# A change to a kernel

A Trainium2 kernel in raw Bass. Each change is traced through the code before it is run; then its result is given, and at the end why.

## The inputs

From the reference program:

~~~python
D_MODEL = 2048
BATCH = 1
SEQ = 256
DEPTH = 1
CHUNK = 64
EPS = 1e-6
M_HEADS = 4
M_DV = 256
M_DQK = 128
M_WIDTH = M_HEADS * M_DV
M_QK_WIDTH = M_HEADS * M_DQK
C_WIDTH = 1024
C_GROUPS = 8
C_KERNEL = 3
D_FF = 5504
F_KERNEL = 3
SPLIT_SIZES = (M_QK_WIDTH, M_QK_WIDTH, M_WIDTH, M_WIDTH, M_HEADS, M_HEADS,
               C_WIDTH, C_WIDTH, C_WIDTH, D_MODEL, D_MODEL)
IN_WIDTH = sum(SPLIT_SIZES)
F_GATE_OFFSET = 2 * M_QK_WIDTH + 2 * M_WIDTH + M_HEADS
DEPTH_2 = 2
N_MIXERS = 2
NORM_EPS = 1e-6
GLA_HEADS = 4
GLA_QK = D_MODEL // 2
GLA_V = D_MODEL
GLA_DK = GLA_QK // GLA_HEADS
GLA_DV = GLA_V // GLA_HEADS
GLA_GATE_RANK = 16
GLA_GATE_TAU = 16.0
GLA_CHUNK = 64
GLA_IN = 2 * GLA_QK + 2 * GLA_V + GLA_GATE_RANK
MLA_HEADS = 16
MLA_Q_RANK = 512
MLA_KV_RANK = 512
MLA_NOPE = 128
MLA_ROPE = 64
MLA_V = 128
MLA_WIDTH = MLA_HEADS * MLA_V
MLA_IN = MLA_Q_RANK + MLA_KV_RANK + MLA_ROPE + MLA_WIDTH
ROPE_THETA = 10000.0
Q_BLOCK = 128
_drawn_inputs = setup_inputs
def setup_inputs(seed=0):
    out = dict(first_inputs(seed))
    for name, value in second_inputs(seed + 1).items():
        if name != "x":
            out[name + "_2"] = value
    return out
def setup_inputs(seed=0):
    import zlib
    import numpy as np
    out = dict(_drawn_inputs(seed))
    spreads = {}
    factors = {'mlstm_head_g': 4.639, 'norm_ffn_g': 2.7, 'ffn_conv_b': 2.699}
    for name, (base, spread) in spreads.items():
        noise = np.random.default_rng([zlib.crc32(name.encode()), seed]).standard_normal(out[name].shape)
        drawn = base * np.exp(spread * noise) if base else spread * noise
        out[name] = __import__('jax').numpy.asarray(drawn.astype(out[name].dtype))
    for name, factor in factors.items():
        out[name] = (out[name] * factor).astype(out[name].dtype)
    return out
~~~

## The kernel

This version passes the check below. Parts that the changes do not touch are left out, as marked.

~~~python
from contextlib import ExitStack
import concourse.bass as bass
from concourse import mybir
P = 128
T = 256
D = 2048
KT = D // P
CHUNK = 64
PI = 3.14159265358979
PI_INSIDE = 3.1415925
EPS = 1e-6
M_HEADS, M_DV, M_DQK = 4, 256, 128
# ... lines 13 to 15 left out
G_HEADS, G_DK, G_DV, G_RANK, G_TAU = 4, 256, 512, 16, 16.0
A_HEADS, A_RANK, A_NOPE, A_ROPE, A_V = 16, 512, 128, 64, 128
# ... lines 18 to 24 left out
PHASES = [
# ... lines 26 to 32 left out
    ("gla", G_HEADS, 24, 4, 4, 1),
# ... lines 34 to 40 left out
PARAMS = [
    ("g_mix", KT), ("g_ffn", KT), ("g_out", KT), ("g_pre0", KT), ("g_post0", KT), ("g_pre1", KT),
    ("g_post1", KT), ("b_gate", 1), ("b_mix", M_HEADS * 10), ("b_merge", 2 * KT), ("g_head", 8),
    ("w_conv", 3 * C_TILES), ("w_ffn", 8 * F_TILES), ("g_gla", G_DV // P), ("g_latent", 8),
# ... lines 45 to 47 left out
def program(nc, x_in, stream_in, params_in, v_bias_in, gk2_in, positions_in, out):
# ... lines 49 to 68 left out
    with ctx:
        def sb(name, shape, dt=fp32):
            return ctx.enter_context(nc.sbuf_tensor(name, shape, dt))
        def sem(name):
            return ctx.enter_context(nc.semaphore(name))
# ... lines 74 to 85 left out
        normed_at = -(-nc.sbuf_base // 32) * 32
        normed = sb("normed", [P, 4, T])
        square_at = nc.sbuf_base
# ... lines 89 to 100 left out
        rcol = sb("rcol", [P, 2])
# ... lines 102 to 108 left out
        class Arena:
            def __init__(self, at):
                self.at = at
            def place(self, name, shape, dt=fp32):
                n = 4
                for s in shape[1:]:
                    n *= s
                t = nc.alloc_sbuf_tensor_at(name, shape, dt, offset=self.at)
                self.at += -(-n // 32) * 32
                assert self.at <= arena_end, (name, self.at - arena_end)
                return t
        a = Arena(arena_start)
# ... lines 121 to 132 left out
        a = Arena(mixer_temps)
# ... lines 134 to 175 left out
        squares_all = Arena(arena_start).place("squares_all", [P, KT, T])
        a = Arena(arena_start)
        f_hi = a.place("f_hi", [P, F_TILES, T], fp32r)
        f_lo = a.place("f_lo", [P, F_TILES, T], fp32r)
        f_pre = a.place("f_pre", [P, 2, T])
        f_gate = a.place("f_gate", [P, T])
        f_val_at = a.at
        f_val = a.place("f_val", [P, T])
        f_silu = a.place("f_silu", [P, T])
        f_act = a.place("f_act", [P, T])
        fsum_hi = Arena(f_val_at).place("fsum_hi", [P, T], fp32r)
        fsum_lo = Arena(f_val_at + 4 * T).place("fsum_lo", [P, T], fp32r)
        square_g = a.place("square_g", [P, 2, T])
        sumsq_g = a.place("sumsq_g", [P, T])
        eps_tile = a.place("eps_tile", [P, P])
        a = Arena(arena_start)
        og_hi = a.place("og_hi", [P, KT, T], fp32r)
        og_lo = a.place("og_lo", [P, KT, T], fp32r)
        y_at = a.at
        y = a.place("y", [P, KT, T])
        restart = a.place("restart", [P, 2, T])
        gcum = a.place("gcum", [P, G_HEADS, 2, T])
        g_log = Arena(arena_start).place("g_log", [P, G_HEADS, 2 * T])
        to_end = a.place("to_end", [P, 2, T])
        e_pos = a.place("e_pos", [P, 2, T])
        e_neg = a.place("e_neg", [P, 2, T])
        e_end = a.place("e_end", [P, 2, T])
        q_e = a.place("q_e", [P, 2, T])
        q_x = a.place("q_x", [P, 2, 2 * CHUNK])
        q_y = a.place("q_y", [P, 2, CHUNK])
# ... lines 206 to 215 stand in the diff
        log_a = a.place("log_a", [P, G_HEADS, 2 * T])
        rank_rows = a.place("rank_rows", [32, T])
        a = Arena((arena_end - 4 * T) // 32 * 32)
        out_rstd = a.place("out_rstd", [P, T])
        a = Arena(y_at + 4 * G_HEADS * 2 * T + 4 * T)
        gk2 = a.place("gk2", [G_RANK + 1, G_HEADS * G_DK])
        rank_low = a.place("rank_low", [G_RANK, T])
        rank_sum = a.place("rank_sum", [G_RANK, T])
        a = Arena(y_at)
        o_sg = a.place("o_sg", [P, 4, T])
        o_sum2 = a.place("o_sum2", [P, 2, T])
        o_sum = a.place("o_sum", [P, T])
        o_std = a.place("o_std", [P, T])
        o_rstd = a.place("o_rstd", [P, T])
        o_norm = a.place("o_norm", [P, 4, T])
        osum_hi = a.place("osum_hi", [P, T], fp32r)
        osum_lo = a.place("osum_lo", [P, T], fp32r)
        a = Arena(arena_start)
        mo_hi = a.place("mo_hi", [P, KT, T], fp32r)
        key_at = a.at
        mo_lo = a.place("mo_lo", [P, KT, T], fp32r)
        key_raw = Arena(key_at).place("key_raw", [P, 2, KT, P])
        y2_at = a.at
        y2 = a.place("y2", [P, KT, T])
        c_hi = a.place("c_hi", [P, 2 * A_TILES, T], fp32r)
        c_lo = a.place("c_lo", [P, 2 * A_TILES, T], fp32r)
        kr_m = a.place("kr_m", [P, 2, T])
        causal = a.place("causal", [P, 3 * P])
        rope_t = a.place("rope_t", [P, 4, T])
        key_w = Arena(a.at).place("key_w", [P, KT, P], fp32r)
# ... lines 246 to 248 left out
        kr = Arena(a.at).place("kr", [P, 2, T])
# ... lines 250 to 256 left out
        a = Arena(y2_at)
        latent = a.place("latent", [P, 2 * A_TILES, T])
        l_square = a.place("l_square", [P, 2 * A_TILES, T])
        a = Arena(y2_at)
# ... lines 261 to 265 left out
        a = Arena(square_at)
        pos_i = a.place("pos_i", [P, T], i32)
        ang = a.place("ang", [P, T])
        turns_i = Arena(square_at).place("turns_i", [P, T], i32)
        turns = Arena(sumsq_at).place("turns", [P, T])
        a = Arena(normed_at)
        red = a.place("red", [P, 2, T])
        wrap = a.place("wrap", [P, 2, T])
        a = Arena(normed_at)
# ... lines 275 to 295 left out
        tok = [pb("tok0"), pb("tok1")]
# ... lines 297 to 316 left out
        rcol_ready = sem("rcol_ready")
# ... lines 318 to 374 left out
        hstd_ready = sem("hstd_ready")
        hm_ready = used_sem("hm_ready")
        hmhi_ready = sem("hmhi_ready")
        hmlo_ready = used_sem("hmlo_ready")
        h_normed = sem("h_normed")
        ychi_ready = sem("ychi_ready")
        yclo_ready = used_sem("yclo_ready")
        merged_ready = used_sem("merged_ready")
        mghi_ready = sem("mghi_ready")
        mglo_ready = used_sem("mglo_ready")
        ftap_ready = sem("ftap_ready")
        fsilu_ready = used_sem("fsilu_ready")
        fact_ready = used_sem("fact_ready")
        fhi_ready = sem("fhi_ready")
        flo_ready = used_sem("flo_ready")
        rope_ready = sem("rope_ready")
        rope_red = sem("rope_red")
        gk_ready = sem("gk_ready")
        gk_taken = sem("gk_taken")
        glog_ready = sem("glog_ready")
        gcum_ready = sem("gcum_ready")
        restart_ready = sem("restart_ready")
        rank_ones = sem("rank_ones")
        rank_ready = sem("rank_ready")
        at_init = sem("at_init")
        qe_ready = used_sem("qe_ready")
        qx_ready = used_sem("qx_ready")
        kk_ready = used_sem("kk_ready")
        decays_ready = used_sem("decays_ready")
# ... lines 404 to 409 stand in the diff
        osum_ready = sem("osum_ready")
        ostat_ready = sem("ostat_ready")
        ostd_ready = sem("ostd_ready")
        fsumhi_ready = sem("fsumhi_ready")
        fsumlo_ready = sem("fsumlo_ready")
        osumhi_ready = sem("osumhi_ready")
        osumlo_ready = used_sem("osumlo_ready")
        og_ready = used_sem("og_ready")
        oghi_ready = sem("oghi_ready")
        oglo_ready = used_sem("oglo_ready")
        oglo_ready_dve = used_sem("oglo_ready_dve")
        cnormed_ready = sem("cnormed_ready")
        chi_ready = sem("chi_ready")
        c_ready = sem("c_ready")
        krm_zero = sem("krm_zero")
        krm_ready = sem("krm_ready")
        causal_ready = sem("causal_ready")
        qrope_ready = used_sem("qrope_ready")
        qprod_ready = sem("qprod_ready")
        logits_ready = sem("logits_ready")
        neg_ready = sem("neg_ready")
        exp_ready = used_sem("exp_ready")
        inv_ready = sem("inv_ready")
        probs_ready = sem("probs_ready")
        ptp_ready = sem("ptp_ready")
        ptr_ready = used_sem("ptr_ready")
        apv_ready = sem("apv_ready")
        aout_ready = used_sem("aout_ready")
# ... lines 438 to 543 left out
        def _(pe):
# ... lines 545 to 574 left out
            def token_tiles(name, i, j, units, per_unit, width, hi, lo, k0=0, between=None):
# ... lines 576 to 579 left out
                for n in range(units):
# ... lines 581 to 583 left out
                    for c in range(per_unit):
                        k = n * per_unit + c
                        wc = slice(c * width, (c + 1) * width)
                        for t in range(2):
                            tt = slice(t * P, (t + 1) * P)
                            o = tok[t][:, 0:width]
# ... lines 590 to 663 left out
            def weighted_values(i):
# ... lines 665 to 668 left out
                for v in range(2):
                    o = att[1][:, v * T:(v + 1) * T]
                    vv = slice(v * P, (v + 1) * P)
                    nc.tensor.matmul(o[:, 0:P], vm[:, 0, vv], early[:, 0:P], start=True, stop=True)
                    nc.tensor.matmul(o[:, P:T], vm[:, 0, vv], early[:, P:T], start=True, stop=False)
                    nc.tensor.matmul(o[:, P:T], vm[:, 1, vv], late, start=False, stop=True)
# ... lines 675 to 763 left out
            def scale_column():
                pe.wait_ge(rstd_ready, NORM["pre0"] + 1)
                pe.wait_ge(tok_taken, FREE + 2 * count(3, "gla", 0, 0))
                for t in range(2):
                    last = nc.tensor.matmul(tok[0][:, t:t + 1], rstd[0:1, t * P:(t + 1) * P], ones[0:1, 0:1],
# ... lines 769 to 783 left out
            def gla(i):
                first = isinstance(i, int)
                for n in range(4):
                    feature_tile("gla", i, 2 * n, n % 2, n // 2, n_hi, n_lo,
                                 between=gate_columns if first and n == 1 else None)
                if first:
                    pe.wait_ge(rcol_ready, 1)
                token_tiles("gla", i, 8, 8, 2, G_DV, n_hi, n_lo)
                pe.wait_ge(gk_taken, G_HEADS)
                pe.wait_ge(qx_ready, FREE + 4 * i + 4)
                pe.wait_ge(kk_ready, FREE + 2 * i + 2)
                for kc in range(4):
                    part = slice(CHUNK * (kc % 2), CHUNK * (kc % 2 + 1))
                    col = T * (kc // 2)
                    src = slice(CHUNK * kc, CHUNK * (kc + 1))
                    nxt = slice(CHUNK * (kc + 1), CHUNK * (kc + 2))
                    jobs = [(k_e, src, q_e, src, CHUNK * kc)]
                    if kc < 3:
                        jobs.append((k_l, src, q_e, nxt, CHUNK * (kc + 1)))
                    if kc == 0:
                        jobs.append((k_l, src, q_x, slice(0, 2 * CHUNK), 2 * CHUNK))
                    if kc == 1:
                        jobs.append((k_l, src, q_y, slice(0, CHUNK), 3 * CHUNK))
                    for keys, ks, queries, qs, at in jobs:
                        width = qs.stop - qs.start
                        for dk in range(2):
                            last = nc.tensor.matmul(att[0][part, col + at:col + at + width],
                                                    keys[:, dk, ks], queries[:, dk, qs],
# ... lines 812 to 824 stand in the diff
                pe.wait_ge(osumlo_ready, FREE + i + 1)
                split_sum(osum_hi, osum_lo).then_inc(ostat_ready, 1)
                feature_tile("gla", i, 22, 1, 3, n_hi, n_lo)
            gla(0)
            with pe.Fori(1, G_HEADS) as i:
                gla(i)
            def part_tile(o, s, ks, hi, lo, first=False, last=False):
                for k in ks:
                    ins = tile(o, s, k % 8, hi, lo, k, first and k == ks[0], last and k == ks[-1])
                return ins
            def glaout_heads(lo_k, hi_k):
                for k in range(lo_k, hi_k, 4):
                    pe.wait_ge(oglo_ready, FREE + k // 4 + 1)
                    pe.wait_ge(oglo_ready_dve, FREE + k // 4 + 1)
            glaout_heads(0, 12)
            first_out = bank(0, "glaout", 0, 0)[:, 0:T]
            part_tile(first_out, unit("glaout", 0, 0), range(0, 8), og_hi, og_lo, first=True).then_inc(unit_done, 1)
            late_slot = unit("glaout", 0, 1)
            part_tile(first_out, late_slot, range(8, 12), og_hi, og_lo)
            second_out = bank(1, "glaout", 0, 0)[:, 0:T]
            part_tile(second_out, unit("glaout", 0, 2), range(0, 8), og_hi, og_lo, first=True)
            glaout_heads(12, 16)
            part_tile(first_out, late_slot, range(12, 16), og_hi, og_lo, last=True).then_inc(unit_done, 2)
            part_tile(second_out, unit("glaout", 0, 3), range(8, 16), og_hi, og_lo, last=True).then_inc(unit_done, 1)
            with pe.Fori(1, KT // 2) as i:
                for m in range(2):
                    feature_tile("glaout", i, 2 * m, m, 0, og_hi, og_lo)
            norm_sum("post0")
# ... lines 853 to 855 left out
            queries = [o[:, 0:T] for o in (acc[0], tok[0], tok[1], acc[1])]
# ... lines 857 to 956 left out
            def outputs(i, n):
# ... lines 958 to 960 left out
                vv = slice(n * A_V, (n + 1) * A_V)
                nc.tensor.matmul(o[:, 0:P], va[:, 0, vv], probs_t[:, n % 2, 0:P], start=True, stop=True)
                nc.tensor.matmul(o[:, P:T], va[:, 0, vv], probs_t[:, n % 2, P:T], start=True, stop=False)
                nc.tensor.matmul(o[:, P:T], va[:, 1, vv], probs_t[:, n % 2, T:3 * P], start=False, stop=True)\
# ... lines 965 to 1008 left out
        def _(act):
# ... lines 1010 to 1013 left out
            def high(u, s, use, pad=False):
# ... lines 1015 to 1017 left out
                if isinstance(u, int) and u in NARROW_UNITS:
                    nc.scalar.activation(low_columns(w_hi, s), low_columns(raw, s), ACT.Copy).then_inc(hi_ready, 1)
                elif pad:
                    nc.scalar.activation(w_hi[:, s, 0:P], raw[:, s, 0:P], ACT.Copy).then_inc(hi_ready, 1)
                else:
                    nc.scalar.activation(w_hi[:, s, :], raw[:, s, :], ACT.Copy).then_inc(hi_ready, 1)
            def unit_is_done(name, i, j):
                act.wait_ge(unit_done, unit_of(name, i, j)[0] + 1)
            def one_square(n, i, m, source, gain=None):
                act.wait_ge(sq_added, FREE + 2 * i + max(POOLED[n] * KT + m - 1, 0))
                ins = nc.scalar.activation(square[:, m, :], source, ACT.Square)
                if gain is not None:
                    ins = nc.scalar.activation(square_g[:, m, :], source, ACT.Square, scale=gain)
                ins.then_inc(sq_ready, 1)
            def norm_std(n, total=att[3][:, 0:T], bias=eps_col[:, :]):
                act.wait_ge(stat_ready, STAT[n] + 1)
                nc.scalar.activation(std[:, :], total, ACT.Sqrt, bias=bias, scale=1.0 / D)\
                    .then_inc(std_ready, 1)
            def column_root(at, columns, scale, bias):
                return nc.scalar.activation(std_c[:, at:at + columns], att[3][:, at:at + columns], ACT.Sqrt,
                                            bias=bias, scale=scale)
# ... lines 1039 to 1041 left out
            nc.scalar.activation(ones_r[:, :], ones[:, :], ACT.Copy)
            nc.scalar.activation(zeros_r[:, :], ones[:, :], ACT.Copy, scale=0.0)
            act.wait_ge(loaded, 16)
            def first_high(k):
                if k % 4 == 0:
                    act.wait_ge(x_loaded[k // 4], 16)
                nc.scalar.activation(n_hi[:, k, :], x[:, k, :], ACT.Identity,
                                     scale=pcols("g_mix")[:, k:k + 1]).then_inc(xhi_ready, 1)
# ... lines 1050 to 1052 left out
            for k in range(KT):
                if k == 2:
                    act.wait_ge(raw_ready[0], 16)
                    nc.scalar.activation(low_columns(w_hi, 0), low_columns(raw, 0), ACT.Copy).then_inc(hi_ready, 1)
                if k == 6:
                    act.wait_ge(raw_ready[1], 16)
                    nc.scalar.activation(w_hi[:, 1, :], raw[:, 1, :], ACT.Copy).then_inc(hi_ready, 1)
# ... lines 1060 to 1067 left out
            def gate_rows():
                act.wait_ge(gates_taken, 2)
                nc.scalar.activation(i_row[0:32, :], i_row[0:32, :], ACT.Identity,
                                     bias=pcols("b_gate")[0:32, :]).then_inc(row_pre, 1)
                chain.link(nc.scalar.activation(f_row[32:64, :], f_row[32:64, :], ACT.Identity,
                                                bias=pcols("b_gate")[32:64, :]))
                chain.link(nc.scalar.activation(f_abs[32:64, :], f_row[32:64, :], ACT.Abs))
            def gate_logs_of_rows():
                chain.link(nc.scalar.activation(f_exp[32:64, :], f_abs[32:64, :], ACT.Exp, scale=-1.0))
                nc.scalar.activation(f_log[32:64, :], f_exp[32:64, :], ACT.Ln, bias=1.0).then_inc(row_log, 1)
            def mix(i):
                first = isinstance(i, int)
                late = LATE if first else 0
                for j in range(24):
                    if j == (12 if first else 5):
                        act.wait_ge(h_ready, FREE + i)
                        act.wait_ge(bcast_ready, i + 1)
                        nc.scalar.activation(a_col[:, :], att[2][:, 0:2], ACT.Copy).then_inc(a_col_ready, 1)
                        act.wait_ge(a_col_ready, i + 1)
                        nc.scalar.activation(decay[:, 0:2, :].rearrange("p b t -> p (b t)"),
                                             att[1][:, 0:T], ACT.Exp, scale=-1.0, bias=a_col[:, 0:1])
                        nc.scalar.activation(decay[:, 2, :], att[1][:, P:T], ACT.Exp, scale=-1.0,
                                             bias=a_col[:, 1:2])
                        nc.scalar.activation(floor[:, :], att[1][:, T:2 * T], ACT.Exp, scale=-1.0)\
# ... lines 1092 to 1099 left out
                    if j == 13 + late:
                        act.wait_ge(hsum_ready, i + 1)
                        act.wait_ge(hsumlo_ready, FREE + i)
                        nc.scalar.activation(hsum_hi[:, :], h_sum[:, :], ACT.Copy).then_inc(hsumhi_ready, 1)
                    if j == 16 + late:
                        act.wait_ge(hstat_ready, i + 1)
                        nc.scalar.activation(h_std[:, :], att[3][:, 0:T], ACT.Sqrt, bias=eps,
                                             scale=1.0 / M_DV).then_inc(hstd_ready, 1)
                    if j == (23 if first else 18):
                        act.wait_ge(hm_ready, FREE + 2 * i + 2)
                        nc.scalar.activation(hm_hi[:, bass.ds(2 * i, 2), :], hm[:, :, :], ACT.Copy)\
                            .then_inc(hmhi_ready, 1)
                    if j in (19, 23):
                        n = (j - 19) // 4
                        act.wait_ge(cz_ready, 2 * i + n + 1)
                        nc.scalar.activation(yc_hi[:, 2 * i + n, :], cz[:, :], ACT.Copy)\
                            .then_inc(ychi_ready, 1)
                    split("mix", i, j)
                    if first and j == 0:
                        act.wait_ge(msum_added, 5)
                        nc.scalar.activation(msum_hi[:, :], squares_all[:, 0, :], ACT.Copy)\
                            .then_inc(msumhi_ready, 1)
                    if first and j == 3:
                        act.wait_ge(unit_done, 3)
                        nc.scalar.activation(gate_low[:, :], att[0][NARROW:P, 0:T], ACT.Copy)\
# ... lines 1125 to 1130 left out
                    if j == (7 if first else 1):
                        taken(act, 1, "mix", i, 0)
                        nc.scalar.activation(qT[:, :], qT[:, :], ACT.Identity,
                                             bias=par_mix[:, i, 0:1]).then_inc(qk_ready, 1)
                    if j == (7 if first else 3):
                        taken(act, 0, "mix", i, 0)
                        nc.scalar.activation(kT[:, :], kT[:, :], ACT.Identity,
# ... lines 1138 to 1143 left out
                    if j in (13, 19):
                        n = (j - 13) // 6
                        taken(act, 1 - n, "mix", i, 2 + n)
                        nc.scalar.activation(cc[:, :], cc[:, :], ACT.Identity,
# ... lines 1148 to 1154 left out
            with act.Fori(0, KT // 2) as i:
                for j in range(12):
                    m, jj = divmod(j, 6)
                    split("merge", i, j)
                    if jj == 5:
                        act.wait_ge(merged_ready, FREE + 2 * i + m + 1)
                        nc.scalar.activation(mg_hi[:, 2 * i + m, :], merged[:, :], ACT.Copy)\
# ... lines 1162 to 1172 left out
            def residual_squares(name, n, per, scale, gain=None):
                def body(i, last):
                    for j in range(per):
                        if j in (per // 2 - 1, per - 1):
# ... lines 1177 to 1180 left out
                            nc.scalar.activation(n_hi[:, 2 * i + m, :], x[:, 2 * i + m, :], ACT.Identity,
                                                 scale=scale[:, i, m:m + 1]).then_inc(xhi_ready, 1)
                            if last and j == per - 1 and n == "ffn":
                                act.wait_ge(sq_added, FREE + KT * (POOLED[n] + 1))
                                nc.scalar.activation(fsum_hi[:, :], sumsq[:, :], ACT.Copy)\
# ... lines 1186 to 1197 left out
            def up_high(i):
                act.wait_ge(fact_ready, FREE + i + 1)
                nc.scalar.activation(f_hi[:, i, :], f_act[:, :], ACT.Copy).then_inc(fhi_ready, 1)
            def up_linear(i, n):
# ... lines 1202 to 1206 left out
                nc.scalar.activation((f_gate, f_val)[n][:, :], f_pre[:, n, :], ACT.Identity,
                                     bias=par_ffn[:, i, 4 * n + 3:4 * n + 4],
                                     scale=par_ffn[:, i, 4 * n + 2:4 * n + 3]).then_inc(flin_ready, 1)
# ... lines 1210 to 1228 left out
            act.wait_ge(rstd_ready, NORM["pre0"] + 1)
            norm_std("out")
            act.dma_start(gk2[:, :], gk2_in).then_inc(gk2_loaded, 16)
            split("rank", None, 0)
            split("rank", None, 1)
            def gate_logs(heads):
                for hd in heads:
                    act.wait_ge(gk_ready, hd + 1)
                    chain.step(nc.scalar.activation(g_log[:, hd, :], att[hd][:, :], ACT.Abs))
                chain.wait()
                for hd in heads:
                    chain.step(nc.scalar.activation(g_log[:, hd, :], g_log[:, hd, :], ACT.Exp, scale=-1.0))
                chain.wait()
                for hd in heads:
                    nc.scalar.activation(g_log[:, hd, :], g_log[:, hd, :], ACT.Ln, bias=1.0)\
                        .then_inc(glog_ready, 1)
            def gla(i):
                for j in range(24):
                    if isinstance(i, int) and j in (2, 3):
                        gate_logs(((0,), (1, 2, 3))[j - 2])
                    if j == 4:
                        act.wait_ge(gcum_ready, 1 if isinstance(i, int) else G_HEADS)
                        act.wait_ge(qx_ready, FREE + 4 * i)
                        act.wait_ge(kk_ready, FREE + 2 * i)
                        nc.scalar.activation(e_pos[:, :, :], gcum[:, i, :, :], ACT.Exp,
                                             scale=1.0 / G_TAU).then_inc(decays_ready, 1)
                        nc.scalar.activation(e_neg[:, :, :], gcum[:, i, :, :], ACT.Exp,
                                             scale=-1.0 / G_TAU).then_inc(decays_ready, 1)
# ... lines 1257 to 1262 stand in the diff
                        for n in range(2):
                            nc.scalar.activation(o_sb[:, 2 * n:2 * n + 2, :], att[1 + n][:, :], ACT.Copy)\
                                .then_inc(osb_ready, 1)
                        for n in range(2):
                            nc.scalar.activation(o_sq[:, 2 * n:2 * n + 2, :], att[1 + n][:, :], ACT.Square)\
                                .then_inc(osq_ready, 1)
                    if j == 20:
                        act.wait_ge(osum_ready, i + 1)
                        act.wait_ge(osumlo_ready, FREE + i)
                        nc.scalar.activation(osum_hi[:, :], o_sum[:, :], ACT.Copy).then_inc(osumhi_ready, 1)
                    if j == 22:
                        act.wait_ge(ostat_ready, i + 1)
                        nc.scalar.activation(o_std[:, :], att[3][:, 0:T], ACT.Sqrt, bias=eps,
                                             scale=1.0 / G_DV).then_inc(ostd_ready, 1)
                    if j != 23:
                        split("gla", i, j)
                    if j in (17, 19, 21, 23):
                        n = (j - 17) // 2
                        taken(act, n % 2, "gla", i, 2 + n // 2)
                        nc.scalar.activation(o_sg[:, n, :], o_sg[:, n, :], ACT.Silu).then_inc(osg_ready, 1)
                    if j in (22, 23):
                        for n in (range(3) if j == 22 else range(3, 4)):
                            act.wait_ge(og_ready, FREE + 4 * i + (n + 1))
                            nc.scalar.activation(og_hi[:, 4 * i + n, :], o_norm[:, n, :], ACT.Copy)\
                                .then_inc(oghi_ready, 1)
                    if j == 23:
                        split("gla", i, j)
            gla(0)
            with act.Fori(1, G_HEADS) as i:
                gla(i)
            def mixer_output(name, n, gain, to, flip):
                def tile_out(i, m, direct=False):
                    unit_is_done(name, i, 2 * m + 1)
# ... lines 1296 to 1300 left out
                    nc.scalar.activation(to[:, 2 * i + m, :], acc[b][:, 0:T], ACT.Identity,
                                         scale=gains(gain)[:, i, m:m + 1]).then_inc(acc_taken[b], 1)
# ... lines 1303 to 1331 left out
            def layer_high(k):
                act.wait_ge(x_updated, k + 1)
                nc.scalar.activation(n_hi[:, k, :], x[:, k, :], ACT.Identity,
                                     scale=pcols("g_pre1")[:, k:k + 1]).then_inc(xhi_ready, 1)
# ... lines 1336 to 1338 left out
            def key_high(n):
                act.wait_ge(key_loaded, 16 * KEY_CHUNKS)
                nc.scalar.activation(key_w[:, :, n * HALF:(n + 1) * HALF], key_raw[:, n, :, 0:HALF], ACT.Copy)\
                    .then_inc(keyhi_ready, 1)
            lat_banks = (acc[0], tok[0], tok[1], acc[1], att[0], att[1], acc[0], acc[1])
            def latent_out(k):
                unit_is_done("latent", None, (6, 7, 8, 9, 10, 11, 13, 15)[k])
                source = lat_banks[k][:, 0:T]
                nc.scalar.activation(l_square[:, k, :], source, ACT.Square).then_inc(lsq_ready, 1)
                ins = nc.scalar.activation(latent[:, k, :], source, ACT.Copy)
# ... lines 1349 to 1352 left out
            def latent_high(group):
                for n in range(A_TILES):
                    act.wait_ge(cnormed_ready, A_TILES * group + n + 1)
                    nc.scalar.activation(c_hi[:, A_TILES * group + n, :], normed[:, n, :], ACT.Copy)\
# ... lines 1357 to 1386 left out
            nc.scalar.activation(kr[0:A_ROPE, 0, :], att[2][A_ROPE:P, T:2 * T], ACT.Copy).then_inc(keylow_ready, 1)
            act.wait_ge(sums_ready, SUMS["latent_q"] + 1)
            nc.scalar.activation(e_c[:, :], att[3][:, 2:4], ACT.Identity, bias=eps_eps_col[:, :], scale=EPS / D)\
# ... lines 1390 to 1405 left out
            def mla(i):
                first = isinstance(i, int)
                for j in range(16):
                    if first and j == 2:
                        latent_high(1)
                    if j in (2, 3):
                        n = j - 2
                        unit_is_done("mla", i, j)
                        nc.scalar.activation(qn[:, 2 * n:2 * n + 2, :], acc[1 - n][:, :], ACT.Copy)\
                            .then_inc(acc_taken[1 - n], 1)
                    if j == 0:
                        unit_is_done("mla", i, j)
                        act.wait_ge(qrope_ready, FREE + 8 * i)
                        nc.scalar.activation(q_r[:, :, :], acc[0][:, :], ACT.Copy)\
# ... lines 1420 to 1424 left out
                    if j == 7:
                        unit_is_done("mla", i, j)
                        for t in range(2):
                            nc.scalar.activation(va[:, t, :], tok[t][:, :], ACT.Copy).then_inc(tok_taken, 1)
# ... lines 1429 to 1436 left out
                    if j in (10, 14):
                        for n in range((j - 10) // 2, (j - 10) // 2 + 2):
                            act.wait_ge(ptp_ready, 4 * i + n + 1)
                            nc.scalar.activation(probs_t[:, n % 2, :], att[n % 2][:, 0:3 * P], ACT.Copy)\
# ... lines 1441 to 1445 left out
                    if j in (13, 15):
                        for n in range(j - 13, j - 11):
                            act.wait_ge(aout_ready, FREE + 4 * i + n + 1)
                            nc.scalar.activation(mo_hi[:, 4 * i + n, :], a_out[:, n, :], ACT.Copy)\
# ... lines 1450 to 1456 left out
        def _(dve):
# ... lines 1458 to 1461 left out
            def rest(u, s, pad=False):
                dve.wait_ge(hi_ready, u + 1)
                if isinstance(u, int) and u in NARROW_UNITS:
                    nc.vector.tensor_tensor(high_columns(w_hi, s), low_columns(raw, s),
                                            low_columns(w_hi, s).bitcast(fp32), ALU.subtract).then_inc(lo_ready, 1)
                elif pad:
                    nc.vector.tensor_tensor(w_lo[:, s, 0:P], raw[:, s, 0:P], w_hi[:, s, 0:P].bitcast(fp32),
                                            ALU.subtract).then_inc(lo_ready, 1)
                else:
                    nc.vector.tensor_tensor(w_lo[:, s, :], raw[:, s, :], w_hi[:, s, :].bitcast(fp32),
                                            ALU.subtract).then_inc(lo_ready, 1)
            def unit_is_done(name, i, j):
                dve.wait_ge(unit_done, unit_of(name, i, j)[0] + 1)
# ... lines 1475 to 1479 left out
            def first_low(k):
                dve.wait_ge(xhi_ready, k + 1)
                nc.vector.scalar_tensor_tensor(
                    out=n_lo[:, k, :], in0=x[:, k, :], scalar=pcols("g_mix")[:, k:k + 1],
                    in1=n_hi[:, k, :].bitcast(fp32), op0=ALU.mult, op1=ALU.subtract).then_inc(xlo_ready, 1)
# ... lines 1485 to 1512 left out
            def gate_sums_of_logs():
                dve.wait_ge(row_log, 1)
                chain.link(nc.vector.tensor_scalar(f_min[32:64, :], f_row[32:64, :], 0.0, None, ALU.min))
                chain.link(nc.vector.tensor_tensor(logf[32:64, :], f_min[32:64, :], f_log[32:64, :],
                                                   ALU.subtract))
# ... lines 1518 to 1522 left out
                chain.link(nc.vector.tensor_tensor(a_row[:, :], i_row[0:M_HEADS, :], b_row[:, :], ALU.subtract))
# ... lines 1524 to 1556 left out
            def values(i, t):
                nc.vector.scalar_tensor_tensor(
                    out=vm[:, t, :], in0=tok[t][:, 0:M_DV], scalar=rcol[:, t:t + 1], in1=v_bias[:, i, :],
# ... lines 1560 to 1573 left out
            def scaled_out(name, i, j, b, to):
                unit_is_done(name, i, j)
                nc.vector.tensor_tensor(to, acc[b][:, 0:T], rstd[:, :], ALU.mult).then_inc(acc_taken[b], 1)
            def mix(i):
                first = isinstance(i, int)
                late = LATE if first else 0
                for j in range(24):
                    if first and j == 1:
# ... lines 1582 to 1585 left out
                        nc.vector.tensor_tensor(msum_lo[:, :], squares_all[:, 0, :],
                                                msum_hi[:, :].bitcast(fp32), ALU.subtract)\
# ... lines 1588 to 1595 left out
                    if j == 7:
                        unit_is_done("mix", i, j)
                        if first:
                            dve.wait_ge(mcol_made, 1)
                            nc.vector.tensor_copy(rcol[:, :], att[3][:, T:T + 2]).then_inc(mcol_ready, 1)
# ... lines 1601 to 1636 left out
                    if j == 14 + late:
                        dve.wait_ge(hsumhi_ready, i + 1)
                        nc.vector.tensor_tensor(hsum_lo[:, :], h_sum[:, :], hsum_hi[:, :].bitcast(fp32),
                                                ALU.subtract).then_inc(hsumlo_ready, 1)
# ... lines 1641 to 1679 left out
            with dve.Fori(0, KT // 2) as i:
                for j in range(12):
# ... lines 1682 to 1686 left out
                    if jj in (4, 5):
                        n = jj - 4
                        unit_is_done("merge", i, j)
# ... lines 1690 to 1698 left out
            def unscaled_low(n, i, m, scale):
                at = UNSCALED[n] * KT
                dve.wait_ge(xhi_ready, 2 * i + (at + m + 1))
                nc.vector.scalar_tensor_tensor(
                    out=n_lo[:, 2 * i + m, :], in0=x[:, 2 * i + m, :], scalar=scale[:, i, m:m + 1],
                    in1=n_hi[:, 2 * i + m, :].bitcast(fp32), op0=ALU.mult, op1=ALU.subtract)\
                    .then_inc(xlo_ready, 1)
            def residual(name, per, n, scale):
                def body(i, last):
                    for j in range(per):
                        if j in (per // 2 - 1, per - 1):
                            m = 2 * j // per
                            unit_is_done(name, i, j)
# ... lines 1712 to 1714 left out
                            if last and j == per - 1:
                                unscaled_low(n, i, m, scale)
                                if n == "ffn":
                                    dve.wait_ge(fsumhi_ready, 1)
                                    nc.vector.tensor_tensor(fsum_lo[:, :], sumsq[:, :],
                                                            fsum_hi[:, :].bitcast(fp32), ALU.subtract)\
# ... lines 1721 to 1723 left out
                        if j in (per // 2 - 1, per - 1) and not (last and j == per - 1):
                            unscaled_low(n, i, m, scale)
# ... lines 1726 to 1730 left out
            def up_scaled(i, n):
                unit_is_done("wup", i, 2 * n + 1)
# ... lines 1733 to 1773 left out
            unit_is_done("rank", None, 1)
# ... lines 1775 to 1785 left out
            def gate_sums(hd):
                dve.wait_ge(glog_ready, hd + 1)
                nc.vector.scalar_tensor_tensor(out=log_a[:, hd, :], in0=att[hd][:, :], scalar=0.0,
                                               in1=g_log[:, hd, :], op0=ALU.min, op1=ALU.subtract)\
# ... lines 1790 to 1794 left out
            def gla(i):
                first = isinstance(i, int)
                def gate_scaled(j):
                    n = (j - 17) // 2
                    unit_is_done("gla", i, j)
# ... lines 1800 to 1805 left out
                def low(n):
                    dve.wait_ge(oghi_ready, 4 * i + (n + 1))
                    return nc.vector.tensor_tensor(og_lo[:, 4 * i + n, :], o_norm[:, n, :],
                                                   og_hi[:, 4 * i + n, :].bitcast(fp32), ALU.subtract)
                for j in range(24):
                    if j in (1, 3):
                        n = j // 2
                        unit_is_done("gla", i, j)
# ... lines 1814 to 1816 left out
                    if j in (5, 7):
                        n = (j - 5) // 2
                        unit_is_done("gla", i, j)
# ... lines 1820 to 1832 left out
                    if j == (2 if first else 0):
                        dve.wait_ge(gcum_ready, 1 if first else G_HEADS)
                        dve.wait_ge(decays_ready, FREE + 3 * i)
                        b = gcum[:, i, :, :].rearrange("p a (c t) -> p (a c) t", t=CHUNK)
                        nc.vector.tensor_tensor(
                            to_end[:, :, :].rearrange("p a (c t) -> p (a c) t", t=CHUNK),
                            b[:, :, CHUNK - 1:CHUNK].to_broadcast([P, 2 * T // CHUNK, CHUNK]), b,
                            ALU.subtract).then_inc(to_end_ready, 1)
                    if j in (4, 5):
                        n = j - 4
                        taken(dve, n, "gla", i, 0)
                        dve.wait_ge(decays_ready, FREE + 3 * i + 1)
                        nc.vector.scalar_tensor_tensor(out=q_e[:, n, :], in0=q_sb[:, n, :],
                                                       scalar=G_DK ** -0.5, in1=e_pos[:, n, :],
                                                       op0=ALU.mult, op1=ALU.mult)\
                            .then_inc(qe_ready, 1)
                    if j == 5:
                        dve.wait_ge(qe_ready, FREE + 2 * i + 2)
                        over1, over2 = 2 * CHUNK - 1, 3 * CHUNK - 1
                        for n in range(2):
                            chain.step(nc.vector.tensor_scalar(
                                q_y[:, n, :], q_e[:, n, 3 * CHUNK:T], e_pos[:, n, over2:over2 + 1],
                                None, ALU.mult))
                        chain.wait()
                        for n in range(2):
                            nc.vector.tensor_scalar(
                                q_x[:, n, 0:CHUNK], q_e[:, n, 2 * CHUNK:3 * CHUNK],
                                e_pos[:, n, over1:over1 + 1], None, ALU.mult).then_inc(qx_ready, 1)
                            nc.vector.tensor_scalar(
                                q_x[:, n, CHUNK:2 * CHUNK], q_y[:, n, :],
                                e_pos[:, n, over1:over1 + 1], None, ALU.mult).then_inc(qx_ready, 1)
# ... lines 1864 to 1870 stand in the diff
                        nc.vector.tensor_copy(a_t[:, 0, P:T], att[0][:, P:T]).then_inc(at_ready, 1)
                        for s in range(2):
                            for p, lo, hi in ((CHUNK, 0, CHUNK), (P, CHUNK, P)):
                                at = s * P
# ... lines 1875 to 1880 stand in the diff
                                                ALU.subtract).then_inc(osumlo_ready, 1)
                    if j == 22:
                        dve.wait_ge(ostd_ready, i + 1)
                        chain.link(nc.vector.reciprocal(o_rstd[:, :], o_std[:, :]))
                        dve.wait_ge(oglo_ready, FREE + i)
                        dve.wait_ge(oglo_ready_dve, FREE + i)
                        dve.wait_ge(osb_ready, 2 * i + 2)
                        for v in range(4):
                            chain.step(nc.vector.scalar_tensor_tensor(
                                out=o_norm[:, v, :], in0=o_sb[:, v, :], scalar=pcols("g_gla")[:, v:v + 1],
                                in1=o_rstd[:, :], op0=ALU.mult, op1=ALU.mult))
                        gate_scaled(23)
                        chain.wait()
                        for n in range(3):
                            product(n)
                    split("gla", i, j)
                    if first and j == 3:
                        dve.wait_ge(rcol_made, 1)
                        nc.vector.tensor_copy(rcol[:, :], tok[0][:, 0:2]).then_inc(rcol_ready, 1)
                        dve.wait_ge(std_ready, NORM["out"] + 1)
                        nc.vector.reciprocal(out_rstd[:, :], std[:, :]).then_inc(rstd_ready, 1)
                        dve.wait_ge(rcol_ready, 1)
            dve.wait_ge(at_init, 2)
            chain.loop(0, 7)
            gla(0)
            with dve.Fori(1, G_HEADS) as i:
                chain.again(i)
                gla(i)
# ... lines 1909 to 1917 left out
            def add_last_normed():
# ... lines 1919 to 1922 left out
                own = [tok[g % 2][:, :].rearrange("p (o t) -> p o t", o=2) for g in range(KT // 4)]
# ... lines 1924 to 1974 left out
            def layer_low(k):
                at = UNSCALED["pre1"] * KT
                dve.wait_ge(xhi_ready, at + k + 1)
                nc.vector.scalar_tensor_tensor(
                    out=n_lo[:, k, :], in0=x[:, k, :], scalar=pcols("g_pre1")[:, k:k + 1],
                    in1=n_hi[:, k, :].bitcast(fp32), op0=ALU.mult, op1=ALU.subtract).then_inc(xlo_ready, 1)
            def key_low(n):
                dve.wait_ge(keyhi_ready, n + 1)
                nc.vector.tensor_tensor(key_w[:, :, A_ROPE + n * HALF:A_ROPE + (n + 1) * HALF],
                                        key_raw[:, n, :, 0:HALF],
                                        key_w[:, :, n * HALF:(n + 1) * HALF].bitcast(fp32), ALU.subtract)\
# ... lines 1986 to 1998 left out
            def latent_low(group):
                for n in range(0, A_TILES, 2):
                    k = A_TILES * group + n
                    dve.wait_ge(chi_ready, k + 2)
                    nc.vector.tensor_tensor(c_lo[:, k:k + 2, :], normed[:, n:n + 2, :],
                                            c_hi[:, k:k + 2, :].bitcast(fp32), ALU.subtract).then_inc(c_ready, 2)
            def rotated(n, to, ready, rows):
                at = A_ROPE * (n % 2)
                nc.vector.tensor_tensor(to[at:at + HALF, :], rope_t[rows, 0, :], rope_t[rows, 1, :],
                                        ALU.subtract).then_inc(ready, 1)
# ... lines 2009 to 2101 left out
            def mla(i):
                first_group = isinstance(i, int)
                for j in range(16):
# ... lines 2105 to 2118 left out
                    if j in (4, 5):
                        n = j - 4
                        unit_is_done("mla", i, j)
# ... lines 2122 to 2147 left out
                    if j in (9, 11, 13, 15):
                        n = (j - 9) // 2
                        unit_is_done("mla", i, j)
# ... lines 2151 to 2170 left out
        def _(pool):
# ... lines 2172 to 2225 left out
            def head_low(i):
                pool.wait_ge(hmhi_ready, i + 1)
                gp.tensor_tensor(hm_lo[:, bass.ds(2 * i, 2), :], hm[:, :, :],
                                 hm_hi[:, bass.ds(2 * i, 2), :].bitcast(fp32), ALU.subtract)\
                    .then_inc(hmlo_ready, 1)
            def conv_low(i, n):
                pool.wait_ge(ychi_ready, 2 * i + n + 1)
                gp.tensor_tensor(yc_lo[:, 2 * i + n, :], cz[:, :],
                                 yc_hi[:, 2 * i + n, :].bitcast(fp32), ALU.subtract)\
# ... lines 2235 to 2244 left out
            with pool.Fori(0, KT // 2) as i:
                for m in range(2):
# ... lines 2247 to 2252 left out
                    gp.tensor_tensor(mg_lo[:, 2 * i + m, :], merged[:, :],
                                     mg_hi[:, 2 * i + m, :].bitcast(fp32), ALU.subtract)\
                        .then_inc(mglo_ready, 1)
            add_squares("ffn")
            with pool.Fori(0, F_TILES) as i:
                pool.wait_ge(fhi_ready, i + 1)
                gp.tensor_tensor(f_lo[:, i, :], f_act[:, :], f_hi[:, i, :].bitcast(fp32), ALU.subtract)\
# ... lines 2260 to 2264 left out
            gp.memset(a_t[:, :, :], 0.0).then_inc(at_init, 1)
# ... lines 2266 to 2270 left out
            with pool.Fori(0, G_HEADS) as i:
                taken(pool, 0, "gla", i, 1)
                taken(pool, 1, "gla", i, 1)
# ... lines 2274 to 2282 left out
                gp.tensor_tensor(og_lo[:, bass.ds(4 * i, 2), :], o_norm[:, 0:2, :],
                                 og_hi[:, bass.ds(4 * i, 2), :].bitcast(fp32), ALU.subtract)\
# ... lines 2285 to 2297 left out
            with pool.Fori(0, A_HEADS // 4) as i:
# ... lines 2299 to 2314 left out
                for n in range(4):
                    pool.wait_ge(mohi_ready, 4 * i + n + 1)
                    gp.tensor_tensor(mo_lo[:, 4 * i + n, :], a_out[:, n, :],
                                     mo_hi[:, 4 * i + n, :].bitcast(fp32), ALU.subtract)\
# ... lines 2319 to 2334 left out
def lay_out(a):
# ... lines 2336 to 2383 left out
    gla = a["l0_gla_w_in_2"]
    qk, vv = G_HEADS * G_DK, G_HEADS * G_DV
    ranks = np.zeros((D, P), np.float32)
    ranks[:, 0:G_RANK] = gla[:, 2 * qk + 2 * vv:]
    put(ranks)
    for h in range(G_HEADS):
        put(gla[:, h * G_DK:(h + 1) * G_DK])
        put(gla[:, qk + h * G_DK:qk + (h + 1) * G_DK])
        put(gla[:, 2 * qk + h * G_DV:2 * qk + (h + 1) * G_DV], G_DV)
        put(gla[:, 2 * qk + vv + h * G_DV:2 * qk + vv + (h + 1) * G_DV])
# ... lines 2394 to 2449 left out
~~~

## The check

Each version is built for the chip and then run in the instruction-level simulator with its race detector on. The run must end, and the outputs must be finite and agree with the reference within bounds. A version can fail by a data race, a semaphore race, a deadlock, NaN or inf, wrong values, a read of memory that it has not written, or a refusal by the build. The simulator fills memory that was never written with NaN and refuses most reads of bytes that still belong to an earlier tile.

## Change 1, to the kernel above

~~~diff
--- before.py
+++ after.py
@@ -206,10 +206,13 @@
         k_sb = a.place("k_sb", [P, 2, T])
         k_e = a.place("k_e", [P, 2, T])
         k_l = a.place("k_l", [P, 2, T])
-        a_t = a.place("a_t", [P, 2, T])
+        a_t = Arena(normed_at).place("a_t", [P, 2, T])
         kept = a.place("kept", [P, P])
         q_sb = a.place("q_sb", [P, 2, T])
-        vg = a.place("vg", [P, 2, G_DV])
+        vg_hi = a.place("vg_hi", [P, 2, G_DV], fp32r)
+        vg_lo = a.place("vg_lo", [P, 2, G_DV], fp32r)
+        a_hi = Arena(square_at).place("a_hi", [P, 2, T], fp32r)
+        a_lo = Arena(normed_at + 8 * T).place("a_lo", [P, 2, T], fp32r)
         o_sb = a.place("o_sb", [P, 4, T])
         o_sq = a.place("o_sq", [P, 4, T])
         a = Arena(y_at)
@@ -404,6 +407,9 @@
         to_end_ready = sem("to_end_ready")
         gscores_ready = sem("gscores_ready")
         at_ready = sem("at_ready")
+        vghi_ready = sem("vghi_ready")
+        ahi_ready = sem("ahi_ready")
+        alo_ready = sem("alo_ready")
         gpv_ready = sem("gpv_ready")
         osb_ready = sem("osb_ready")
         osq_ready = sem("osq_ready")
@@ -812,13 +818,17 @@
                                                     start=dk == 0, stop=dk == 1)
                 last.then_inc(gscores_ready, 1)
                 feature_tile("gla", i, 16, 0, 2, n_hi, n_lo)
-                pe.wait_ge(at_ready, 5 * i + 5)
+                pe.wait_ge(alo_ready, i + 1)
                 pe.wait_ge(tok_taken, FREE + 2 * count(3, "gla", i, 1))
                 for v in range(4):
                     o = att[1 + v // 2][:, (v % 2) * T:(v % 2 + 1) * T]
                     vv = slice(v * P, (v + 1) * P)
-                    nc.tensor.matmul(o, vg[:, 0, vv], a_t[:, 0, :], start=True, stop=False)
-                    last = nc.tensor.matmul(o[:, P:T], vg[:, 1, vv], a_t[:, 1, P:T], start=False, stop=True)
+                    nc.tensor.matmul(o, vg_hi[:, 0, vv], a_hi[:, 0, :], start=True, stop=False)
+                    nc.tensor.matmul(o, vg_hi[:, 0, vv], a_lo[:, 0, :], start=False, stop=False)
+                    nc.tensor.matmul(o, vg_lo[:, 0, vv], a_hi[:, 0, :], start=False, stop=False)
+                    nc.tensor.matmul(o[:, P:T], vg_hi[:, 1, vv], a_hi[:, 1, P:T], start=False, stop=False)
+                    nc.tensor.matmul(o[:, P:T], vg_hi[:, 1, vv], a_lo[:, 1, P:T], start=False, stop=False)
+                    last = nc.tensor.matmul(o[:, P:T], vg_lo[:, 1, vv], a_hi[:, 1, P:T], start=False, stop=True)
                 last.then_inc(gpv_ready, 1)
                 feature_tile("gla", i, 18, 1, 2, n_hi, n_lo)
                 feature_tile("gla", i, 20, 0, 3, n_hi, n_lo)
@@ -1257,6 +1267,15 @@
                         act.wait_ge(to_end_ready, i + 1)
                         nc.scalar.activation(e_end[:, :, :], to_end[:, :, :], ACT.Exp,
                                              scale=1.0 / G_TAU).then_inc(decays_ready, 1)
+                    if j == 15:
+                        unit_is_done("gla", i, j)
+                        act.wait_ge(rcol_ready, 1)
+                        for t in range(2):
+                            nc.scalar.activation(vg_hi[:, t, :], tok[t][:, :], ACT.Identity,
+                                                 scale=rcol[:, t:t + 1]).then_inc(vghi_ready, 1)
+                    if j == 16:
+                        act.wait_ge(at_ready, 5 * i + 5)
+                        nc.scalar.activation(a_hi[:, :, :], a_t[:, :, :], ACT.Copy).then_inc(ahi_ready, 1)
                     if j == 18:
                         act.wait_ge(gpv_ready, i + 1)
                         act.wait_ge(og_ready, FREE + 4 * i)
@@ -1864,7 +1883,10 @@
                     if j == 15:
                         unit_is_done("gla", i, j)
                         for t in range(2):
-                            nc.vector.tensor_scalar(vg[:, t, :], tok[t][:, :], rcol[:, t:t + 1], None, ALU.mult)\
+                            dve.wait_ge(vghi_ready, 2 * i + t + 1)
+                            nc.vector.scalar_tensor_tensor(
+                                out=vg_lo[:, t, :], in0=tok[t][:, :], scalar=rcol[:, t:t + 1],
+                                in1=vg_hi[:, t, :].bitcast(fp32), op0=ALU.mult, op1=ALU.subtract)\
                                 .then_inc(tok_taken, 1)
                     if j == 16:
                         dve.wait_ge(gscores_ready, i + 1)
@@ -1875,6 +1897,9 @@
                                 nc.vector.copy_predicated(
                                     a_t[0:p, s, at + lo:at + hi], kept[0:p, lo:hi].bitcast(i32),
                                     att[0][0:p, s * T + at + lo:s * T + at + hi]).then_inc(at_ready, 1)
+                        dve.wait_ge(ahi_ready, i + 1)
+                        nc.vector.tensor_tensor(a_lo[:, :, :], a_t[:, :, :], a_hi[:, :, :].bitcast(fp32),
+                                                ALU.subtract).then_inc(alo_ready, 1)
                     if j == 20:
                         dve.wait_ge(osumhi_ready, i + 1)
                         nc.vector.tensor_tensor(osum_lo[:, :], o_sum[:, :], osum_hi[:, :].bitcast(fp32),
~~~

### Trace

**Step 1. The diff, in order.**
- Buffers: `a_t` moves to `normed_at`. `vg` becomes `vg_hi` and `vg_lo` (fp32r). `a_hi` goes at `square_at`, `a_lo` at `normed_at + 8 * T`. `o_sb` and `o_sq` shift.
- Semaphores: `vghi_ready`, `ahi_ready`, `alo_ready`.
- PE: waits `alo_ready` instead of `at_ready`; six fp32r matmuls per `v` into `att[1]`, `att[2]`.
- ACT: at j = 15 it writes `vg_hi` from `tok[t]`; at j = 16 it writes `a_hi`.
- DVE: at j = 15 it writes `vg_lo` after `vghi_ready`; at j = 16 it writes `a_lo` after `ahi_ready`.

**Step 2. Space in the arena.** Offsets from `arena_start`, with [P, T] fp32 = 1024 bytes: `og_hi` ends at 16384, `og_lo` 32768, `y` 49152, `restart` 51200, `gcum` 59392, `to_end` 61440, `e_pos` 63488, `e_neg` 65536, `e_end` 67584, `q_e` 69632, `q_x` 70656, `q_y` 71168, `k_sb` 73216, `k_e` 75264, `k_l` 77312, `kept` 77824, `q_sb` 79872, `vg_hi` 83968, `vg_lo` 88064, `o_sb` 92160, `o_sq` 96256.

Does `o_sq` reach `out_rstd`? With `F_TILES` = 43 (5504 / 128), the f arena is 88064 for the two splits, then 2048 + 4 · 1024 + 2048 + 1024 + 512, ending at 97792. So `arena_end` is at least 97792 and `out_rstd` starts at 96768 or later. 96256 is below it by 512 bytes: no overlap and no failed assert.

**Step 3. New neighbours of the shifted buffers.** `o_sq` now covers 92160 to 96256, where `f_act`'s end, `square_g` (94208 to 96256) and the like lived. `square_g` serves the sums pooled for "out". ACT issues `norm_std("out")` before `gla(0)`, after `stat_ready`, so the sums were already formed; `o_sq` is written at j = 18 after `gpv_ready`. `vg_hi` and `vg_lo` cover old `f_lo` bytes. PE read those in the down projection, before unit 15 of gla, and matmuls complete in order by the TensorE page of the Trainium skill. ACT waits on that unit, so the write comes later.

**Step 4. The borrowed homes.** `normed` is [P, 4, T], 4096 bytes. `a_t` takes 0 to 2048, `a_lo` 2048 to 4096 (8 · T = 2048): exact fit, disjoint. `a_hi` needs 2048 bytes at `square_at`; `square[:, m, :]` has m up to 1, so it matches in size.

Is `square` live in gla? Its pooled sums precede `rstd_ready` for "pre0" and "out", on which ACT and DVE wait. The next squares belong to "post0", after glaout units that PE issues after the last `a_hi` read. `red`, `wrap`, `pos_i`, `ang` and `turns_i` share these bytes too. `rope_t` begins at 49152 + 16384 + 2048 + 1536 = 69120, overlapping `q_e`, so its final writes cannot happen inside gla. Whether the reduced angles or the positions are produced earlier stands in lines left out. The zeros of `a_t` must also survive from the memset to the last head; no printed line writes `normed` in that window, and the waits before the memset are left out.

**Step 5. `vg_hi` and `vg_lo`, PSUM.** ACT at j = 15 waits on unit 15, then `rcol_ready` 1, which DVE raised at j = 3 of `gla(0)`. It reads `tok[0]`, then `tok[1]`. DVE waits `2 * i + t + 1`: for i = 0 values 1 and 2, for i = 1 values 3 and 4, for i = 3 values 7 and 8. So DVE reads `tok[0]` only once ACT has finished it; ACT may then be on `tok[1]`, another bank. `tok_taken` still rises by DVE, after ACT's read, so PE's later overwrite is ordered behind both. DVE's instruction has one PSUM input, `tok[t]`, and one SBUF tensor: legal.

Overwriting `vg_hi` for i = 1: PE's unit 15 of that head follows its reads for head 0, and DVE's read of the old `vg_hi` preceded `tok_taken`, which PE awaited. `vg_lo` has the same guard through `unit_is_done`.

**Step 6. `a_t`, `a_hi`, `a_lo`.** Per head, `at_ready` rises once by the copy and four times by the predicated copies: 5, 10, 15, 20. ACT waits `5 * i + 5`, so all five are complete. DVE then waits `ahi_ready` i + 1, which also orders its own reads of `a_t` behind its writes. PE waits `alo_ready` i + 1: 1, 2, 3, 4.

Next head's `a_t` writes follow `ahi_ready` of this head. The next `a_hi` write follows `gpv_ready` at j = 18 on ACT, hence PE's reads and DVE's read. The next `a_lo` write follows `gscores_ready` i + 2, issued after PE's previous value matmuls. ACT reads all of `a_t`, including `a_t[:, 1, 0:P]`: the memset in full wrote that, and DVE waited `at_init` 2 before raising `at_ready`. No unwritten byte is read.

**Step 7. Can the new waits deadlock?** ACT now blocks before `split("gla", i, 15)` for unit 15, and before split 16 for `at_ready`. How far does split run ahead? DVE calls `gate_scaled(23)` before its split 22, so its low parts for unit 23 exist after split 21: lead of at least two. Those low parts wait for ACT's high parts. ACT waits `og_ready` after split 22 and before split 23, so its lead is at least one, which covers unit 15 by split 14.

For j = 16, DVE reaches its score copies only after split 15, which with lead two needs the high part of unit 17. ACT has done splits to 15, which gives 17 if its lead is also two. ACT fills units 0 and 1 while still handling x, before the phases, so it runs ahead; by how much is not shown by that. The body of `split` is left out. PE needs only units to 15 for `gscores_ready`, and 16 and 17 before its `alo_ready` wait.

**Step 8. Arithmetic and flags.** hi·hi + hi·lo + lo·hi drops only lo·lo, as the projections do. The first matmul covers all of `o` with `start=True`; the later ones add on columns whose bits it set. For v = 1 the start clears bits in the bank of v = 0, but that group is finished and its data stays, by the PSUM page. Chunk 1 keys touch only `o[:, P:T]`: `a_hi[:, 1, 0:P]` is zero and skipped. All matmul operands are fp32r, written as such by ACT or DVE. `bitcast(fp32)` on the subtracted part matches the existing splits.

**Step 9. Weighing.** Every printed access closes. The riskiest new access is `a_t` in `normed`, whose zeros must last through four heads; `dve.wait_ge(at_init, 2)` orders the first use, and no printed line reuses the bytes. ACT's lead in `split` and the timing of the rope scratch are the remaining hidden points, giving a possible hang or race. The forecast is a pass.

Verdict before the run: it passes the check (chance of passing: 77 in 100).

### Result

The version passed the check. It also gave the right result on a Trainium2 chip.

## Why change 1 passed

A near version read memory that it had not written, or went out of bounds:

~~~text
RuntimeError: Attempt to read data for sbuf tensor out_rstd_142 (id: 125) accessed memory that's potentially conflicting with
  - o_sq_139 (line 116, 
~~~

From that version to this one:

~~~diff
--- before.py
+++ after.py
@@ -207,10 +207,10 @@
         k_e = a.place("k_e", [P, 2, T])
         k_l = a.place("k_l", [P, 2, T])
-        a_t = a.place("a_t", [P, 2, T])
+        a_t = Arena(normed_at).place("a_t", [P, 2, T])
         kept = a.place("kept", [P, P])
         q_sb = a.place("q_sb", [P, 2, T])
         vg_hi = a.place("vg_hi", [P, 2, G_DV], fp32r)
         vg_lo = a.place("vg_lo", [P, 2, G_DV], fp32r)
-        a_hi = Arena(normed_at).place("a_hi", [P, 2, T], fp32r)
+        a_hi = Arena(square_at).place("a_hi", [P, 2, T], fp32r)
         a_lo = Arena(normed_at + 8 * T).place("a_lo", [P, 2, T], fp32r)
         o_sb = a.place("o_sb", [P, 4, T])
~~~

The place most easily broken is the top of the arena. `out_rstd` is not stacked behind the other buffers: it sits at `(arena_end - 4 * T) // 32 * 32`, and `place` only asserts `self.at <= arena_end`, so an overlap builds silently. It is written in `gla(0)` at j = 3, and `o_sq` is written at j = 18.

Splitting `vg` adds 4096 bytes. In the near version `a_t` also stayed in the arena, so `o_sq` ended at 98304 bytes from `arena_start`. The message names a read of `out_rstd` conflicting with `o_sq`. The reading line is not printed. That version passed the assert, so `arena_end` is at least 98304, and the overlap puts the start of `out_rstd` between 97280 and 98304.

`a_t = Arena(normed_at).place("a_t", [P, 2, T])` removes 2048 bytes, and `o_sq` ends at 96256, below `out_rstd` by at least 1024. Since `a_t` takes `normed_at`, `a_hi` moves to `square_at`; `a_lo` at `normed_at + 8 * T` starts exactly where `a_t` ends.

The rule, that two live buffers may not share bytes, comes from the message and the placement code. The new handoffs of `vg_hi`, `a_hi` and `a_lo` are closed by the waits on `vghi_ready`, `ahi_ready` and `alo_ready`. The chip result is reported separately from the simulator pass; the near version on a chip is not run.

The trace in hindsight. Step 2 decided it: it compared the end of `o_sq`, 96256, with the lowest possible start of `out_rstd`, 96768. The recount agrees, and the near message names this very pair. 

Step 4 rested on left-out lines for the shape of `square`, the waits before the memset and the time of the rope scratch. Step 7 assumed a lead of two for ACT's `split`, whose body is not printed. Step 8's "as the projections do" rests on a `tile` body that is left out. The pass settles that no hang, and no overlap seen by the simulator, arose from these; it does not show the exact lead.

To carry over. When a change grows buffers stacked in an arena that also has a buffer placed back from its end, add up the stack in bytes against that buffer's start, since the assert compares only with the arena's end.
